# A change to a kernel

A Trainium2 kernel in raw Bass. Each change is traced through the code before it is run; then its result is given, and at the end why.

## The inputs

From the reference program:

~~~python
D_MODEL = 1024
BATCH = 1
SEQ = 256
DEPTH = 2
CHUNK = 64
HEAD_DIM = 64
SWA_HEADS = 8
SWA_KV_HEADS = 2
SWA_GROUP = SWA_HEADS // SWA_KV_HEADS
SWA_WINDOW = 128
SWA_WIN_CHUNKS = (SWA_WINDOW + CHUNK - 1) // CHUNK
RWKV_HEADS = 4
RWKV_W_RANK = 64
RWKV_A_RANK = 64
RWKV_G_RANK = 128
RWKV_GN_EPS = 64e-5
FOX_HEADS = 4
FOX_BLOCK = 128
DSA_HEADS = 4
IDX_HEADS = 4
IDX_DIM = 64
DSA_TOPK_MAX = 256
DSA_BLOCK = 128
D_FF = 2816
N_EXPERTS = 8
TOP_K = 2
D_FF_EXPERT = 1408
N_DENSE = (DEPTH + 1) // 2
N_MOE = DEPTH // 2
N_BRANCHES = 4
DN_ALPHA = (2 * DEPTH) ** 0.25
DN_BETA = (8 * DEPTH) ** -0.25
LN_EPS = 1e-5
ATTN_SCALE = HEAD_DIM ** -0.5
IDX_SCALE = IDX_DIM ** -0.5
IDX_W_SCALE = IDX_HEADS ** -0.5
SWA_Q = SWA_HEADS * HEAD_DIM
SWA_KV = SWA_KV_HEADS * HEAD_DIM
RWKV_W = RWKV_HEADS * HEAD_DIM
FOX_W = FOX_HEADS * HEAD_DIM
DSA_W = DSA_HEADS * HEAD_DIM
MIX_WIDTHS = (SWA_Q, RWKV_W, FOX_W, DSA_W)
MIX_WIDTH = SWA_Q + RWKV_W + FOX_W + DSA_W
D_IN = sum(IN_GROUPS)
def setup_inputs(seed=0):
    out = dict(first_inputs(seed))
    for name, value in second_inputs(seed + 1).items():
        if name != "x":
            out[name + "_2"] = value
    return out
def setup_inputs(seed=0):
    import zlib
    import numpy as np
    out = dict(_drawn_inputs(seed))
    spreads = {}
    factors = {'swa_sinks': 8.0,
     'rwkv_w_up': 8.0,
     'rwkv_a0': 7.995,
     'rwkv_k_k': 8.0,
     'rwkv_k_a': 3.975,
     'rwkv_gn_g': 4.98,
     'rwkv_gn_b': 7.933,
     'gate_bias': 3.769,
     'router_b': 4.769,
     'b_mod_2': 2.89,
     'norm_mix_2': 8.0,
     'moba_q_norm_2': 8.0,
     'moba_k_norm_2': 8.0,
     'moba_out_norm_2': 8.0,
     'diff_q_norm_2': 8.0,
     'diff_k_norm_2': 8.0,
     'diff_lambda_2': 4.545,
     'diff_subln_2': 8.0,
     'norm_ffn_2': 7.114}
    for name, (base, spread) in spreads.items():
        noise = np.random.default_rng([zlib.crc32(name.encode()), seed]).standard_normal(out[name].shape)
        drawn = base * np.exp(spread * noise) if base else spread * noise
        out[name] = __import__('jax').numpy.asarray(drawn.astype(out[name].dtype))
    for name, factor in factors.items():
        out[name] = (out[name] * factor).astype(out[name].dtype)
    return out
~~~

## The kernel

This version passes the check below. Parts that the changes do not touch are left out, as marked.

~~~python
from contextlib import ExitStack, contextmanager
import math
import numpy as np
import concourse.bass as bass
from concourse import mybir
F32 = mybir.dt.float32
U32 = mybir.dt.uint32
I32 = mybir.dt.int32
ALU = mybir.AluOpType
ACT = mybir.ActivationFunctionType
AX = mybir.AxisListType.X
P = 128
D = 1024
KT = D // P
SEQ = 256
NT = SEQ // P
DEPTH = 2
# ... lines 18 to 40 left out
ALPHA = (2 * DEPTH) ** 0.25
# ... lines 42 to 53 left out
RWKV_IN = (3, 4, 5, 6)
# ... lines 55 to 63 left out
HEAD_GAINS = {"moba_q": "moba_q_norm_2", "moba_k": "moba_k_norm_2", "diff_q": "diff_q_norm_2",
# ... lines 65 to 75 left out
        if kind not in self.sems:
# ... lines 77 to 86 left out
    def ready(self, kind, *key, back=0):
        value, looped = self.known.value[(kind, key)] if self.known else (1, False)
        if looped:
            step = self.known.per_turn[kind]
            return self.sem(kind), self.turn * step + (value + self.credit(kind) - back * step)
        return self.sem(kind), value
    @contextmanager
    def turns(self, eng, n, inner=None):
        before = dict(self.count)
# ... lines 96 to 104 left out
        for kind, c in self.count.items():
            if c > before.get(kind, 0):
                self.per_turn[kind] = c - before.get(kind, 0)
def build(nc, a, out, known):
    with ExitStack() as ctx:
        S = Signals(nc, ctx, known)
        made, ready = S.made, S.ready
        def sb(name, shape, dt=F32):
            return ctx.enter_context(nc.sbuf_tensor(name, shape, dt))
        ring = sb("ring", [P, SLOTS, SLOT])
# ... lines 115 to 143 left out
        arena = sb("arena", [P, ARENA])
        psum = ctx.enter_context(nc.psum_tensor("psum", [P, 8, 512], F32))
# ... lines 146 to 196 left out
        mergedT = view(KT, SEQ, at=10 * D)
# ... lines 198 to 202 left out
        number, before = view(WIDE), view(P)
        onehot, ranked, assigned = view(NT, 2, N_EXP), view(NT, 2, N_EXP), view(NT, N_EXP)
        rank, over, code = [view(NT, 2) for _ in range(3)]
# ... lines 206 to 250 left out
        xs = view(NT, D)
# ... lines 252 to 280 left out
        def unit_list(segment):
            kind, l = segment
            if kind == "in":
                w = kview(a["w_in"][l])
                for i in RWKV_IN + FILL_IN:
# ... lines 286 to 313 left out
        def expert_units():
            ks = [a[n][0].rearrange("e (k p) c -> p e k c", p=P) for n in ("exp_w1", "exp_w3")]
            fs = a["exp_w2"][0].rearrange("e (f p) d -> p e f d", p=P)
            for q in range(SETS):
                es_ = slice(SET * q, SET * q + SET)
                for c in range(BLOCKS - 1):
                    for w, src in zip(("w1", "w3"), ks):
                        for kp in range(KT // 2):
                            yield (w, q, c, kp), [(2, 0, 256, src[:, es_, 2 * kp:2 * kp + 2, 256 * c:256 * c + 256])]
                for kp in range(KT // 2):
                    yield ("w13", q, kp), [(2, P * i, P, src[:, es_, 2 * kp:2 * kp + 2, FF - P:FF])
                                           for i, src in enumerate(ks)]
# ... lines 326 to 336 left out
        segments = []
        for l in range(DEPTH):
            segments += [("in", l), ("gate", l), ("out", l), ("ffn1", l) if l == 0 else ("moe", l)]
        for l in range(DEPTH):
            segments += [("in2", l), ("out2", l), ("ffn2", l)]
        def dense_weights(seg, l):
            if seg == "ffn1":
                return a["ffn_w1"][0], a["ffn_w3"][0], a["ffn_w2"][0]
            return a["w_gate_2"][l], a["w_up_2"][l], a["w_down_2"][l]
        def slot_of():
            n = [0]
            def take():
                n[0] += 1
                return (n[0] - 1) % SLOTS
            return take
        def barrier_of(eng):
            n = [0]
            def come():
                n[0] += 1
                eng.drain()
                eng.sem_inc(S.sem("phase_over"), 1)
                eng.wait_ge(S.sem("phase_over"), 4 * n[0])
            return come
        block = ctx.enter_context(nc.Block())
        def gate_place(j):
            return j // 4, j % 4
        @block.sync
# ... lines 364 to 370 stand in the diff
                if len(order) >= SLOTS:
                    sp.wait_ge(*ready("pe_job", "unit", *order[-SLOTS][0]))
                for c0, n, src in parts:
                    k = src.shape[1]
                    if c0 is None:
                        dst = ring[:, slot, 0:k * D].rearrange("p (k c) -> p k c", k=k)
                    else:
# ... lines 378 to 383 stand in the diff
                        load(unit, parts)
                elif seg == "moe":
                    def load_expert_unit(u):
                        slot = x_slots[u % X_SLOTS]
                        for n, c0, w, src in x_units[u][1]:
                            dst = slot.rearrange("p (e k c) -> p e k c", e=SET, k=n)
                            for x_ in range(SET):
                                sp.dma_start(dst[:, x_, :, c0:c0 + w] if n > 1 else dst[:, x_, 0, c0:c0 + w],
                                             src[:, x_]).then_inc(S.sem("x_slot%d" % (u % X_SLOTS)), 16)
                    assert len(order) == BEFORE_MOE
                    for u in range(AHEAD):
                        sp.wait_ge(*ready("pe_job", "unit", *order[u - SLOTS][0]))
                        load_expert_unit(u)
                    sp.wait_ge(*ready("dve", "rounds"))
                    sp.wait_ge(*ready("pe_job", "router"))
                    n_rounds = sp.value_load(rounds_i[0:1, 0:1], min_val=1, max_val=3)
                    n = len(x_units)
                    with S.turns(sp, n_rounds):
                        for u in range(AHEAD, n + AHEAD):
                            if u >= X_SLOTS:
                                sp.wait_ge(*ready("x_pe", "unit", *x_units[u - X_SLOTS][0]))
                            else:
                                sp.wait_ge(*ready("x_pe", "unit", *x_units[u - X_SLOTS + n][0], back=1))
                            load_expert_unit(u % n)
                    sp.wait_ge(*ready("pe_job", "spread", 0, 0))
                    for u in range(AHEAD):
                        sp.wait_ge(S.sem("x_slot%d" % u), x_landed(u, n_rounds))
                    del order[:]
# ... lines 412 to 417 stand in the diff
            sp.wait_ge(S.sem("stored"), 16 * NT)
        @block.gpsimd
        def _(pool):
            barrier = barrier_of(pool)
            def step(ins, *key):
                ins.then_inc(*made("pool", *key))
                pool.wait_ge(S.sem("pool"), S.count["pool"])
            def fill_where(t, pattern, cm, base, fill, op=ALU.not_equal):
                step(pool.affine_select(out=t, in_=t, compare_op=op, fill=fill, base=base,
                                        pattern=pattern, channel_multiplier=cm))
            step(pool.memset(ident[:], 0.0))
            pool.affine_select(out=ident[:], in_=ident[:], compare_op=ALU.not_equal, fill=1.0, base=0,
                               pattern=[[-1, P]], channel_multiplier=1).then_inc(*made("pool", "ident"))
            for t in (block_ones, eye, level, level0):
                step(pool.memset(t[:], 0.0))
            step(pool.memset(ones[:], 1.0))
            step(pool.memset(chunk_gate[:], 1.0))
            step(pool.memset(chunk_gate[:, 0:SEQ:CH], 0.0))
            for i in range(2):
                step(pool.memset(block_ones[HD * i:HD * i + HD, HD * i:HD * i + HD], 1.0))
            step(pool.memset(tri[:], 1.0))
            for p0 in (0, CH):
                ps = slice(p0, p0 + CH)
                fill_where(eye[ps, :], [[-1, CH]], 1, 0, 1.0)
                fill_where(tri[ps, 0, :], [[1, CH]], -1, -1, 0.0, ALU.is_ge)
                fill_where(tri[ps, 1, :], [[1, CH]], -1, 0, 0.0, ALU.is_ge)
                for l in range(6):
# ... lines 445 to 483 left out
                pool.wait_ge(*ready("act", "trig"))
                for i, name in enumerate(("moba_q", "moba_k", "diff_q", "diff_k")):
                    pool.dma_start(turn_g[:, i].rearrange("p a b -> p (a b)"),
                                   a[HEAD_GAINS[name]][l][0:2 * ROPE_HALF].rearrange("(o d) -> o d", o=1)
                                   .broadcast_to([P, 2 * ROPE_HALF])).then_inc(*made("turn_g", l, by=16))
                pool.dma_start(lam_rows[:].rearrange("p i d -> p (i d)"),
                               a["diff_lambda_2"][l].rearrange("i d -> (i d)").rearrange("(o d) -> o d", o=1)
                               .broadcast_to([P, 256])).then_inc(*made("lam_rows", l, by=16))
                if l == 0:
                    pool.wait_ge(*ready("act", "par"))
                    for i in range(DEPTH):
                        q0 = poff["moba_q"][0]
                        for p0 in (0, HD):
                            step(pool.memset(par[p0:p0 + 2 * ROPE_HALF, i, q0:q0 + 4], 1.0))
                        step(pool.tensor_scalar(prm(i, "diff_sub"), prm(i, "diff_sub"), 1.0 - lambda_init(i), None,
                                                ALU.mult))
                pool.wait_ge(*ready("turn_g", l))
                wide = [P, NT, 2, ROPE_HALF]
                for i in range(4):
                    step(pool.tensor_tensor(tabA[:, i], trig_cos[:].unsqueeze(2).broadcast_to(wide),
                                            turn_g[:, i].unsqueeze(1).broadcast_to(wide), ALU.mult))
                    for side in range(2):
                        step(pool.tensor_tensor(tabB[:, i, :, side, :], trig_sin[:, :, side, :],
                                                turn_g[:, i, 1 - side].unsqueeze(1).broadcast_to([P, NT, ROPE_HALF]),
                                                ALU.mult), "tables", l)
            for kind in CREDITED:
                if known:
# ... lines 511 to 516 stand in the diff
                    step(pool.iota(number_i, [[1, WIDE]], base=0, channel_multiplier=0))
                    step(pool.tensor_copy(number[:], number_i))
                    step(pool.memset(before[:], 1.0))
                    pool.affine_select(out=before[:], in_=before[:], compare_op=ALU.is_ge, fill=0.0, base=-1,
                                       pattern=[[1, P]], channel_multiplier=-1).then_inc(*made("pool", "numbers"))
                    turn_tables(0)
                    spread_rows(0)
            pool.wait_ge(*ready("pe_job", "out2", 0, NT - 1))
            fetch_modulation(1)
            turn_tables(1)
            spread_rows(1)
        @block.scalar
        def _(act):
            barrier = barrier_of(act)
            def step(ins, *key):
                ins.then_inc(*made("act", *key))
            def two(v):
                return v.rearrange("p (a b) -> p a b", a=2)
            def dma(dst, src):
                act.dma_start(dst, src).then_inc(*made("param", by=16))
            def load_rows(l, g, b, *key):
                for i, r in enumerate((g, b)):
                    act.dma_start(rows[:, i, :], r.rearrange("(o d) -> o d", o=1).broadcast_to([P, D]))\
                        .then_inc(*made("rows", *key, by=16))
            def keep_mod_rows(l):
                act.wait_ge(*ready("pe_job", "mod_rows", l, 0))
                step(act.copy(mod_rows[0:97, 0:4, :].rearrange("p c f -> p (c f)"),
# ... lines 544 to 550 left out
            def transposed(tag, t):
                act.wait_ge(*ready("pe_job", "xt", *tag, t))
                for j in range(2):
                    step(act.copy(xT[:, 4 * j:4 * j + 4, t * P:t * P + P],
                                  psum[:, 2 * t + j, :].rearrange("p (a b) -> p a b", a=4)), "xt", *tag, t)
# ... lines 556 to 675 left out
            def load_params():
                act.wait_ge(*ready("slot2", "unit", "in", 0, 5))
# ... lines 678 to 680 left out
                with nc.allow_non_contiguous_dma(reason="a few vectors of at most 1024 numbers"):
                    for l in range(DEPTH):
                        for name, n in PARAMS:
                            if name == "r_k":
                                src = a["rwkv_r_k"][l].rearrange("(t h) d -> t (h d)", t=2)
                            elif name in HEAD_GAINS:
                                twice = 1 if name == "diff_sub" else 2
                                src = a[HEAD_GAINS[name]][l].rearrange("(o r d) -> o r d", o=1, r=1)\
                                    .broadcast_to([1, twice, P // twice])
                            elif name == "gate_b":
                                src = a["gate_bias"][l].rearrange("b (t p) -> (b t) p", p=P)
                            else:
                                src = a[colmaj[name]][l].rearrange("(t p) -> t p", p=P)
# ... lines 694 to 697 left out
                            dma(dst, src)
# ... lines 699 to 707 left out
            for l in range(DEPTH):
                if l == 0:
                    transposed(("b1", l), 0)
                    transposed(("b1", l), 1)
# ... lines 712 to 759 left out
                                      psum[:, 4 * g, 0:256]), "U", l, lv, g)
                    fill(l, G[4][lv - 1], (6, 7))
                for c in range(NC):
                    act.wait_ge(*ready("pe_job", "X", l, c))
                    step(act.activation(RS[:, c % 2].rearrange("p h v -> p (h v)"), psum[:, 0, 0:P],
                                        ACT.Copy, scale=-1.0), "RS", l, c)
                    fill(l, G[5][c], (6, 7))
                    act.wait_ge(*ready("pe_job", "SA", l, c))
                    step(act.copy(SA[:, c % 2].rearrange("p h v -> p (h v)"), psum[:, 1, 0:P]), "SA", l, c)
                    act.wait_ge(*ready("pe_job", "Y", l, c))
                    step(act.copy(yv[:, :, c * CH:(c + 1) * CH],
                                  psum[:, 2, 0:2 * CH].rearrange("p (a b) -> p a b", a=2)), "y", l, c)
                act.wait_ge(*ready("pe_job", "var", l))
                step(act.activation(sq[:], psum[:, 5, :].rearrange("p (a b) -> p a b", a=2), ACT.Sqrt,
                                    bias=eps[:, 1:2], scale=1.0 / HD), "gn", l)
                fill(l, G[9], (6,))
                barrier()
                w = kview(a["w_branch"][l])
                act.dma_start(wb_first[:], w[:, 0:5, :]).then_inc(*made("wb", l, by=16))
                act.wait_ge(*ready("dve", "fox_abs", l))
                step(act.activation(fox_t[0:4, 1, :], fox_t[0:4, 1, :], ACT.Exp, scale=-1.0), "fox_exp", l)
                act.wait_ge(*ready("act", "fox_exp", l))
                step(act.activation(fox_t[0:4, 1, :], fox_t[0:4, 1, :], ACT.Ln, bias=1.0), "fox_ln", l)
                fill(l, in_attention(l), (0, 1))
                attention(l)
                barrier()
                act.dma_start(wb_last[:], w[:, 5:10, :]).then_inc(*made("wb", l, by=16))
                fill(l, G[8], (0, 1))
# ... lines 788 to 798 stand in the diff
                if l == 1:
                    act.wait_ge(*ready("dve", "router_gap"))
                    step(act.activation(e2, e2, ACT.Exp), "router_exp")
                if l == 0:
                    act.wait_ge(*ready("dve", "angles"))
                    for side, sign in ((0, -1.0), (1, 1.0)):
                        step(act.activation(trig_sin[:, :, side, :], two(ang[:, 1, :]), ACT.Sin, scale=sign))
                    step(act.activation(trig_cos[:], two(ang[:, 2, :]), ACT.Sin), "trig")
                if l == 0:
                    feed_forward("ffn1", 0)
                else:
                    experts()
# ... lines 811 to 818 stand in the diff
                act.wait_ge(*(ready("dve", "res", l, t) if which == "ffn" else ready("dve", "ln", "ln2", 1, t) if l == 0
                              else ready("dve", "acc", "ffn2", 0, t)))
                step(act.activation(xs[:, t, :], x[:, t, :], ACT.Square, accum_out=ss16[:, t:t + 1]),
                     "ms", which, l, t)
                act.wait_ge(*ready("act", "ms", which, l, t))
                step(act.activation(sd[:, t:t + 1], ss16[:, t:t + 1], ACT.Sqrt, bias=eps[:, 2:3],
                                    scale=1.0 / D), "rms", which, l, t)
            def modulate(which, l, t):
                i = 0 if which == "mix" else 1
                act.wait_ge(*ready("dve", "mod_ready", l))
                act.wait_ge(*ready("pe_job", "xt", which, l, t))
                for k in range(4, KT):
                    step(act.activation(xT[:, k, t * P:t * P + P], psum[:, 2 * t + 1, (k - 4) * P:(k - 4) * P + P],
                                        ACT.Identity, scale=modcol[:, l, 8 + 24 * i + k:9 + 24 * i + k],
                                        bias=modcol[:, l, 24 * i + k:24 * i + k + 1]), "modulated", which, l, t)
            def keep_rows(l):
                for i in range(2):
                    act.wait_ge(*ready("pe_job", "spread", l, i))
                    step(act.copy(grow[:, i, :], psum[:, 4 + 2 * i:6 + 2 * i, :].rearrange("p b f -> p (b f)")),
                         "grow", l, i)
            def square_heads(l, n):
                i = ORDER2[n]
                act.wait_ge(*ready("pe_job", "in2", l, i))
                q = QK.index(i)
                if q >= 2:
                    act.wait_ge(*ready("dve", "headsum", l, QK[q - 2]))
                step(act.activation(tsq[:, q % 2, :], psum[:, n % 2, :], ACT.Square, scale=HD ** -0.5), "sq", l, i)
# ... lines 846 to 991 left out
        def _(pe):
            barrier = barrier_of(pe)
            take = slot_of()
            def job(ins, *key):
                ins.then_inc(*made("pe_job", *key))
            def unit(*key):
                slot = take()
                pe.wait_ge(*ready("slot%d" % slot, "unit", *key))
                return ring[:, slot, :]
            def used(*key):
                S.also("pe_job", "unit", *key)
            def turn(src, tag, t, made_by=None):
                if made_by is not None:
                    pe.wait_ge(*ready("dve", *made_by, t))
                for k in range(KT):
                    ins = pe.transpose(psum[:, 2 * t + k // 4, (k % 4) * P:(k % 4) * P + P],
                                       src[:, t, k * P:k * P + P], ident[:])
# ... lines 1009 to 1049 left out
            def fill(l, n, banks):
                for _ in range(n):
# ... lines 1052 to 1057 left out
                    w = unit(*key)
# ... lines 1059 to 1070 left out
                    used(*key)
# ... lines 1072 to 1083 left out
            def down(key, s, w2, tiles=(0, 1)):
# ... lines 1085 to 1093 left out
                if tiles[-1] == 1:
                    job(ins, "down", *key, s)
                    used(key, "w2", s)
                elif last:
                    job(ins, "sum", *key)
            def first_step(key, hand_over):
                wt = [unit(key, w, 0) for w in ("w1", "w3")]
                for t in range(NT):
                    hand_over(t)
                    for i in range(2):
# ... lines 1104 to 1108 left out
                        if t == 1:
                            job(ins, ("h1", "h3")[i], *key, 0)
                            used(key, ("w1", "w3")[i], 0)
            def dense(key, hand_over):
                first_step(key, hand_over)
                w2 = unit(key, "w2", 0)
                for s in range(1, FFN_STEPS):
                    for i, (w, what, eng) in enumerate((("w1", "silu", "act"), ("w3", "g", "dve"))):
# ... lines 1117 to 1119 left out
                        wt = unit(key, w, s)
# ... lines 1121 to 1123 left out
                        used(key, w, s)
                    if s < FFN_STEPS - 1:
                        down(key, s - 1, w2)
                        w2 = unit(key, "w2", s)
# ... lines 1128 to 1131 left out
                w2_last = unit(key, "w2", last)
# ... lines 1133 to 1137 left out
            def experts():
# ... lines 1139 to 1167 left out
                def spread_unit(key, k0, o, n):
                    slot = xunit(*key)
                    for k2 in range(2):
                        k = k0 + k2
                        for g in range(GROUPS):
                            w0 = (2 * (g * GRP // ROOM) + k2) * 256
# ... lines 1174 to 1177 left out
                def block(q, c, w):
                    for kp in range(KT // 2):
# ... lines 1180 to 1182 left out
                        xjob(ins, "unit", w, q, c, kp)
                    S.also("x_pe", "h1" if w == "w1" else "h3", q, c)
                def last_block(q):
                    c = BLOCKS - 1
                    for kp in range(KT // 2):
# ... lines 1188 to 1190 left out
                        xjob(ins, "unit", "w13", q, kp)
# ... lines 1192 to 1213 left out
                def down_unit(q, d, j):
# ... lines 1215 to 1226 left out
                    xjob(ins, "unit", "w2", q, d, j)
# ... lines 1228 to 1237 left out
                with S.turns(pe, n_rounds):
# ... lines 1239 to 1242 left out
                    for q in range(SETS):
# ... lines 1244 to 1247 left out
                        block(q, 0, "w3")
                        block(q, 1, "w1")
                        turn_block(q, 0)
                        block(q, 1, "w3")
                        block(q, 2, "w1")
                        turn_block(q, 1)
                        block(q, 2, "w3")
                        block(q, 3, "w1")
                        turn_block(q, 2)
                        block(q, 3, "w3")
                        turn_scatter(q)
                        block(q, 4, "w1")
                        turn_block(q, 3)
                        block(q, 4, "w3")
                        last_block(q)
                        for j in range(FT):
                            down_unit(q, 0, j)
                            if j == 2:
                                turn_block(q, BLOCKS - 1)
                            elif j > 2 and q + 1 < SETS:
                                gather_tokens(q + 1, j - 3)
                        for j in range(FT):
                            down_unit(q, 1, j)
                            if j in (2, 4):
                                scatter_rows(q, 0, j // 2 - 1)
                        if q + 1 < SETS:
                            pe.wait_ge(*ready("x_act", "xg", q + 1, KT - 2))
# ... lines 1275 to 1297 stand in the diff
                    pe.wait_ge(*ready("dve", "sm", l, UNITS1[i - 2]))
                q, k = qk_of(kind, hp)
                for h in range(2):
                    hd = 2 * hp + h
                    four = slice(HD * h, HD * h + 4)
                    head = ident[four, HD * h + hd:HD * h + hd + 1]
                    for qt, (k0, nk) in enumerate(KEYS):
                        dst = psum[:, 2 * (i % 2) + h, k0:k0 + nk]
                        ins = pe.matmul(dst, q[hb(h), qt * P:qt * P + P], k[hb(h), 0:nk],
                                        start=True, stop=(kind != "fox"))
                        if kind == "fox":
                            pe.matmul(dst, head.broadcast_to([4, P]), fox_t[four, 1, 0:nk], start=False, stop=False)
                            ins = pe.matmul(dst, fox_t[four, 0, qt * P:qt * P + P], head.broadcast_to([4, nk]),
                                            start=False, stop=True)
                job(ins, "s", l, u)
            def qk_of(kind, hp):
                if kind == "swa":
                    return swa_q[:, hp, :], swa_k[:, hp // 2, :]
                if kind == "fox":
                    return fox_q[:, hp, :], fox_k[:, hp, :]
                return dsa_q[:, hp, :], dsa_k
            def v_of(kind, hp, h, k):
                hd = 2 * hp + h
                if kind == "swa":
                    g = hp // 2
                    return swa_v[:, k, g * HD:g * HD + HD]
                if kind == "fox":
                    return fox_v[:, k, hd * HD:hd * HD + HD]
# ... lines 1326 to 1359 left out
            def project(l, n):
# ... lines 1361 to 1364 left out
                w = unit("in2", l, i)
# ... lines 1366 to 1368 left out
                used("in2", l, i)
# ... lines 1370 to 1423 left out
            def join(l, t, k):
# ... lines 1425 to 1429 left out
                if t == 0 and k % 2 == 0:
                    joined[k // 2] = unit("out2", l, k // 2)
# ... lines 1432 to 1439 left out
                elif t == 1 and k % 2 == 1:
                    job(ins, "out2", l, "row", k // 2)
                if t == 1 and k % 2 == 1:
                    used("out2", l, k // 2)
            joined = {}
            for l in range(DEPTH):
# ... lines 1446 to 1448 left out
                for t in range(NT):
                    if l == 0:
                        pe.wait_ge(S.sem("x_in%d" % t), 16)
                    turn(x, ("b1", l), t, ("ln", "ln2", 0) if l == 1 else None)
                    pe.wait_ge(*ready("act", "xt", "b1", l, t))
                    for n, i in enumerate(RWKV_IN[0:2]):
                        if t == 0:
                            first.append(unit("in", l, i))
# ... lines 1457 to 1462 left out
                        if t == 1:
                            job(ins, "in", l, i)
                            used("in", l, i)
                for i in RWKV_IN[2:4]:
                    w = unit("in", l, i)
# ... lines 1468 to 1470 left out
                    used("in", l, i)
# ... lines 1472 to 1504 left out
                def token_copy(i, g):
                    src = (mix[:, 4:6, :], Bh[:], kh[:])[i]
# ... lines 1507 to 1510 left out
                    for cc in range(2):
                        for ct in range(2):
                            c = 2 * g + cc
                            ins = pe.transpose(psum[0:CH, (3, 7)[g], cc * 256 + ct * P:cc * 256 + ct * P + P],
                                               src[:, ct, c * CH:(c + 1) * CH], ident[:])
# ... lines 1516 to 1608 left out
                barrier()
                fill_in.clear()
                for t in range(NT):
                    ins = pe.transpose(psum[0:4, 2, t * P:t * P + P], forget[:, t, :], ident[:])
                job(ins, "forget", l)
                for qt in range(NT):
                    nk = P * (qt + 1)
                    for h2 in range(2):
                        for h in range(2):
                            ins = pe.matmul(psum[:, 4 + 2 * qt + h, h2 * 256:h2 * 256 + nk],
                                            dsa_qi[hb(h), h2, qt * P:qt * P + P], dsa_ki[hb(h), 0:nk],
                                            start=True, stop=True)
                    job(ins, "idx", l, qt)
                fill(l, in_attention(l), (0, 1))
                for b in (0, 1):
                    if b in fill_in:
                        pe.wait_ge(*ready("act", "filled", l, fill_in[b]))
                pe.wait_ge(*ready("dve", "pick", l, NT - 1))
                attention(l)
                barrier()
                fill_in.clear()
                fill(l, G[8], (0, 1))
                pe.wait_ge(*ready("wb", l))
                for c in range(KT):
                    if c >= 2:
                        pe.wait_ge(*ready("dve", "prod", l, c - 2))
                    for b in range(4):
                        rows_of = (range(0, 4), range(4, 6), range(6, 8), range(8, 10))[b]
                        dst = psum[:, 4 + 2 * (c % 2) + b // 2, (b % 2) * 256:(b % 2) * 256 + 256]
                        for k in rows_of:
# ... lines 1639 to 1655 stand in the diff
                    job(ins, "router")
                    pe.wait_ge(*ready("dve", "router_logits"))
                    experts()
            for l in range(DEPTH):
                if l == 0:
                    spread(0)
                else:
                    turn_mod(1, 3)
                first = []
                for t in range(NT):
                    turn_scaled("mix", l, t)
                    modulated("mix", l, t)
                    for n in range(2):
                        if t == 0:
                            first.append(unit("in2", l, ORDER2[n]))
                        ins = token_tile(psum[:, n, t * 256:t * 256 + 256], first[n], 0, 256, t)
                        if t == 1:
                            job(ins, "in2", l, ORDER2[n])
                            used("in2", l, ORDER2[n])
                if l == 1:
                    spread(1)
                del turned_last[:]
                project(l, 2)
                turn_heads(l, 0)
                project(l, 3)
                turn_heads(l, 1)
                project(l, 4)
# ... lines 1683 to 1748 left out
        def _(dve):
            barrier = barrier_of(dve)
            def step(ins, *key):
                ins.then_inc(*made("dve", *key))
                dve.wait_ge(S.sem("dve"), S.count["dve"])
# ... lines 1754 to 1761 left out
            def norm_sums(src, t, *key):
                for h in range(2):
                    free(dve.bn_stats(stat[:, t, h, :], src[:, t, h * 512:h * 512 + 512]))
                dve.wait_ge(S.sem("dve"), S.count["dve"])
                step(dve.bn_aggr(mv[:, t, :], stat[:, t, :, :].rearrange("p h s -> p (h s)")), "var", *key, t)
            def norm_rows(src, t, *key):
                dve.wait_ge(*ready("act", "sd", *key, t))
                step(dve.reciprocal(rs[:, t:t + 1], sd[:, t:t + 1]))
                step(dve.scalar_tensor_tensor(out=x[:, t, :], in0=src[:, t, :], scalar=mv[:, t, 0:1],
# ... lines 1771 to 1805 left out
            def add_dense(seg, l, t):
                key = (seg, l)
                dve.wait_ge(*(ready("pe_job", "sum", *key) if t == 0 else ready("pe_job", "down", *key, FFN_STEPS - 1)))
                for h in range(2):
                    xh = x[:, t, h * 512:h * 512 + 512]
                    ys = psum[:, 4 + 2 * t + h, :]
                    if seg == "ffn1":
                        step(dve.scalar_tensor_tensor(out=xh, in0=xh, scalar=ALPHA, in1=ys, op0=ALU.mult,
                                                      op1=ALU.add), "acc", *key, t)
                    else:
                        gs = xs[:, t, h * 512:h * 512 + 512]
# ... lines 1817 to 1899 left out
            def angles():
# ... lines 1901 to 1903 left out
                for dst, quarter in ((1, 0.0), (2, 0.25)):
                    src = ang[:, 1, :] if dst == 1 else ang[:, 0, :]
                    if dst == 1:
                        step(dve.tensor_copy(ang[:, 0, :], ang[:, 1, :]))
                        src = ang[:, 0, :]
                    step(dve.tensor_scalar(ang[:, dst, :], src, 1.0 / (2 * math.pi), quarter, ALU.mult, ALU.add))
# ... lines 1910 to 1912 left out
                    step(dve.tensor_tensor(ang[:, dst, :], ang[:, dst, :], src, ALU.add))
# ... lines 1914 to 1957 left out
            def choose(qt, half):
                k0, nk = KEYS[qt]
                rounds_of = TOPK // 16
                for rnd in range(rounds_of * half, rounds_of * (half + 1)):
                    src = picked[:, (rnd - 1) % 2, 0:nk] if rnd else score[:, qt, 0:nk]
                    step(dve.max(m8, src))
                    step(dve.match_replace(picked[:, rnd % 2, 0:nk], m8, src, TAKEN))
# ... lines 1965 to 2060 left out
            for l in range(DEPTH):
# ... lines 2062 to 2154 left out
                barrier()
# ... lines 2156 to 2160 left out
                step(dve.tensor_scalar(fox_t[low, 0, :], fox_t[low, 0, :], 0.0, None, ALU.min))
                dve.wait_ge(*ready("act", "fox_ln", l))
                step(dve.tensor_tensor(fox_t[low, 0, :], fox_t[low, 0, :], fox_t[low, 1, :], ALU.subtract))
                step(dve.memset(fox_t[low, 2, :], 1.0))
                step(dve.tensor_tensor_scan(fox_t[low, 3, :], fox_t[low, 2, :], fox_t[low, 0, :], 0.0, ALU.mult,
                                            ALU.add))
                for i, val in enumerate((1.0 / SCALE, -1.0 / SCALE)):
                    for four in (low, slice(HD, HD + 4)):
                        step(dve.tensor_scalar(fox_t[four, i, :], fox_t[low, 3, :], val, None, ALU.mult), "fox_c", l)
                for qt, (k0, nk) in enumerate(KEYS):
                    dve.wait_ge(*ready("pe_job", "idx", l, qt))
                    for h2 in range(2):
                        for h in range(2):
                            dst = score[:, qt, 0:nk] if h2 + h == 0 else part[:, 0:nk]
                            step(dve.tensor_scalar(dst, psum[:, 4 + 2 * qt + h, h2 * 256:h2 * 256 + nk], 0.0,
                                                   dsa_wi[:, qt, 2 * h2 + h:2 * h2 + h + 1], ALU.max, ALU.mult),
                                 "pick", l, qt)
                            if h2 + h:
                                step(dve.tensor_tensor(score[:, qt, 0:nk], score[:, qt, 0:nk], part[:, 0:nk], ALU.add))
                    step(dve.tensor_tensor(score[:, qt, 0:nk], score[:, qt, 0:nk], mask[:, 2, k0:k0 + nk], ALU.add))
                attention(l)
                barrier()
                for c in range(KT):
                    dve.wait_ge(*ready("act", "sig", l, c))
                    dve.wait_ge(*ready("pe_job", "branch", l, c))
                    for b in range(2):
                        step(dve.tensor_tensor(two(prod[:, c % 2, b, :]), zb[:, 2 * b:2 * b + 2, c, :],
# ... lines 2188 to 2200 stand in the diff
                    residual(t)
                    norm_sums(x, t, "ln1", l)
                    norm_rows(x, t, "ln1", l)
                if l == 1:
                    for t in range(NT):
                        step(dve.tensor_scalar(acc[:, t, :], x[:, t, :], ALPHA, None, ALU.mult))
                    dve.wait_ge(*ready("pe_job", "router"))
                    step(dve.tensor_tensor(logit[:], psum[:, 4, 0:16].rearrange("p (t e) -> p t e", t=NT),
                                           router_b[:].unsqueeze(1).broadcast_to([P, NT, N_EXP]), ALU.add),
                         "router_logits")
                    for t in range(NT):
                        step(dve.max(top8[:, t, :], logit[:, t, :]))
                        step(dve.max_index(idx8[:, t, :].bitcast(U32), top8[:, t, :], logit[:, t, :]))
                    step(dve.tensor_copy(idxf[:], idx8.bitcast(U32)))
                    step(dve.tensor_tensor(e2, top8[:, :, 1], top8[:, :, 0], ALU.subtract), "router_gap")
                    dve.wait_ge(*ready("act", "router_exp"))
                    step(dve.tensor_scalar(wts[:, :, 0], e2, 1.0, None, ALU.add))
                    step(dve.reciprocal(wts[:, :, 0], wts[:, :, 0]))
                    step(dve.tensor_tensor(wts[:, :, 1], wts[:, :, 0], e2, ALU.mult))
                if l == 0:
                    angles()
                    dense(("ffn1", 0))
                    dve.wait_ge(*ready("rows", "ln2", 0))
                    for t in range(NT):
                        add_dense("ffn1", 0, t)
                        norm_sums(x, t, "ln2", 0)
                        norm_rows(x, t, "ln2", 0)
# ... lines 2228 to 2240 left out
            for l in range(DEPTH):
# ... lines 2242 to 2304 left out
                masked(l, 7)
                differ(l, 7)
                out_sums(l, 6)
                norm_outs(l, 6)
                out_sums(l, 7)
                norm_outs(l, 7)
                def residual2(t):
                    dve.wait_ge(*ready("pe_job", "out2", l, t))
                    for h in range(2):
                        hs = slice(h * 512, h * 512 + 512)
                        step(dve.tensor_tensor(xs[:, t, hs], psum[:, 4 * t + h, :], grow[:, 0, hs], ALU.mult))
                        step(dve.tensor_tensor(x[:, t, hs], x[:, t, hs], xs[:, t, hs], ALU.add), "res", l, t)
                for t in range(NT):
                    residual2(t)
                    scaled("ffn", l, t)
                    modulate("ffn", l, t)
                dense(("ffn2", l))
            for t in range(NT):
                add_dense("ffn2", DEPTH - 1, t)
        return S
def lambda_init(l):
    return 0.8 - 0.6 * math.exp(-0.3 * l)
ORDER2 = [0, 2, 4, 1, 3, 5, 6, 8, 10, 7, 9, 11]
V2 = [4, 5, 10, 11]
HEADS2 = [0, 1, 2, 3, 6, 7, 8, 9]
QK = [i for i in ORDER2 if i not in V2]
UNITS1 = [("swa", hp) for hp in range(4)] + [("fox", hp) for hp in range(2)] + [("dsa", hp) for hp in range(2)]
# ... lines 2332 to 2338 stand in the diff
        "w_out", "ln_g", "ln_b", "ffn_w1", "ffn_w3", "ffn_w2", "router_w", "router_b", "exp_w1", "exp_w3",
        "exp_w2", "c_2", "positions_2", "w_mod_2", "b_mod_2", "norm_mix_2", "w_in_2", "moba_q_norm_2",
        "moba_k_norm_2", "moba_out_norm_2", "diff_q_norm_2", "diff_k_norm_2", "diff_lambda_2",
        "diff_subln_2", "w_out_2", "norm_ffn_2", "w_gate_2", "w_up_2", "w_down_2"]
def program(arrays, known, bacc):
    nc = bacc.Bacc("TRN2", target_bir_lowering=False, num_devices=1)
    a = {}
    for name in _INS:
        v = arrays["in_" + name]
        a[name] = nc.dram_tensor("in_" + name, v.shape, mybir.dt.from_np(v.dtype), kind="ExternalInput").ap()
    out = nc.dram_tensor("out_0", (1, SEQ, D), F32, kind="ExternalOutput").ap()
    return nc, build(nc, a, out, known)
def kernel(**inputs):
    import concourse.bacc as bacc
    from concourse.bass_utils import run_bass_kernel_spmd as run
    arrays = {"in_" + name: np.ascontiguousarray(inputs[name]) for name in _INS}
    _, known = program(arrays, None, bacc)
    nc, _ = program(arrays, known, bacc)
    r = run(nc, [arrays], core_ids=[0])
    return r.results[0]["out_0"]
~~~

## The check

Each version is built for the chip and then run in the instruction-level simulator with its race detector on. The run must end, and the outputs must be finite and agree with the reference within bounds. A version can fail by a data race, a semaphore race, a deadlock, NaN or inf, wrong values, a read of memory that it has not written, or a refusal by the build. The simulator fills memory that was never written with NaN and refuses most reads of bytes that still belong to an earlier tile.

## Change 1, to the kernel above

~~~diff
--- before.py
+++ after.py
@@ -364,7 +364,7 @@
         def _(sp):
             take = slot_of()
             order = []
-            for t in range(NT):
+            def load_tokens(t):
                 sp.dma_start(x[:, t, :], a["x"][0, t * P:(t + 1) * P, :]).then_inc(*made("x_in%d" % t, by=16))
             def load(unit, parts):
                 slot = take()
@@ -378,6 +378,7 @@
                         dst = ring[:, slot, :].rearrange("p (k c) -> p k c", k=KT)[:, :, c0:c0 + n]
                     sp.dma_start(dst, src).then_inc(*made("slot%d" % slot, "unit", *unit, by=16))
                 order.append((unit, 0))
+            load_tokens(0)
             for seg, l in segments:
                 if seg in ("ffn1", "ffn2"):
                     for unit, parts in dense_units((seg, l), *dense_weights(seg, l)):
@@ -412,6 +413,8 @@
                 else:
                     for unit, parts in unit_list((seg, l)):
                         load(unit, parts)
+                        if unit == ("in", 0, RWKV_IN[0]):
+                            load_tokens(1)
             for t in range(NT):
                 sp.wait_ge(*ready("dve", "acc", "ffn2", DEPTH - 1, t))
                 sp.dma_start(out[0, t * P:(t + 1) * P, :], x[:, t, :]).then_inc(S.sem("stored"), 16)
@@ -511,6 +514,8 @@
                     pool.sem_inc(S.sem(kind), known.per_turn[kind])
             for b in range(N_BARRIERS):
                 barrier()
+                if (b + 1) % BARRIERS_1 == 0:
+                    pool.wait_ge(*ready("dve", "merged", b // BARRIERS_1, KT - 1))
                 if b == BARRIERS_1 - 1:
                     fetch_modulation(0)
                 if b == 2 * BARRIERS_1 - 1:
@@ -788,11 +793,10 @@
                 act.wait_ge(*ready("act", "filled", l, FILLS - 1))
                 for c in range(KT):
                     step(act.activation(zb[:, :, c, :], zb[:, :, c, :], ACT.Sigmoid), "sig", l, c)
-                barrier()
                 warm_roots("ln1", l)
                 norm_root(0, "ln1", l)
+                transposed(("f1", l), 0)
                 norm_root(1, "ln1", l)
-                transposed(("f1", l), 0)
                 act.wait_ge(*ready("dve", "ln", "ln1", l, NT - 1))
                 load_rows(l, a["ln_g"][l, 1], a["ln_b"][l, 1], "ln2", l)
                 transposed(("f1", l), 1)
@@ -811,8 +815,8 @@
                 if l == 0:
                     warm_roots("ln2", l)
                     norm_root(0, "ln2", l)
+                    transposed(("b1", 1), 0)
                     norm_root(1, "ln2", l)
-                    transposed(("b1", 1), 0)
                     act.wait_ge(*ready("dve", "ln", "ln2", l, NT - 1))
                     transposed(("b1", 1), 1)
             def row_sum(which, l, t):
@@ -1275,23 +1279,25 @@
                             pe.wait_ge(*ready("x_dve", "xg", q + 1, KT - 1))
                     scatter_rows(SETS - 1, 1, 0)
                     scatter_rows(SETS - 1, 1, 1)
-            def out_rows(kind, l, src):
+            def out_rows(l):
                 ws = []
                 for t in range(NT):
                     for k2 in range(4):
                         if t == 0:
-                            ws.append(unit(kind, l, k2))
+                            ws.append(unit("out", l, k2))
                         for i in range(2):
                             k = 2 * k2 + i
+                            if t == 0:
+                                pe.wait_ge(*ready("dve", "merged", l, k))
                             for h in range(2):
-                                ins = pe.matmul(psum[:, 4 + 2 * t + h, :], src[:, k, t * P:t * P + P],
+                                ins = pe.matmul(psum[:, 2 * t + h, :], mergedT[:, k, t * P:t * P + P],
                                                 ws[k2][:, i * D + h * 512:i * D + h * 512 + 512],
                                                 start=(k == 0), stop=(k == KT - 1))
                         if t == NT - 1 and k2 < 3:
-                            job(ins, kind, l, "row", k2)
-                            used(kind, l, k2)
-                    job(ins, kind, l, t)
-                used(kind, l, 3)
+                            job(ins, "out", l, "row", k2)
+                            used("out", l, k2)
+                    job(ins, "out", l, t)
+                used("out", l, 3)
             def scores(l, i, u):
                 kind, hp = u
                 if i >= 2:
@@ -1639,17 +1645,15 @@
                             ins = pe.matmul(dst, (wb_first[:, k] if k < 5 else wb_last[:, k - 5])[:, c * P:c * P + P], oT[:, k, :],
                                             start=(k == rows_of[0]), stop=(k == rows_of[-1]))
                     job(ins, "branch", l, c)
-                barrier()
-                out_rows("out", l, mergedT)
+                out_rows(l)
                 def normalised(t):
                     turn(x, ("f1", l), t, ("ln", "ln1", l))
                     pe.wait_ge(*ready("act", "xt", "f1", l, t))
                 if l == 0:
                     dense(("ffn1", 0), normalised)
                 else:
-                    normalised(0)
-                    normalised(1)
                     for t in range(NT):
+                        normalised(t)
                         for k in range(KT):
                             ins = pe.matmul(psum[:, 4, t * 8:t * 8 + 8], xT[:, k, t * P:t * P + P], router[:, k, :],
                                             start=(k == 0), stop=(k == KT - 1))
@@ -2188,13 +2192,12 @@
                                                two(psum[:, 4 + 2 * (c % 2) + b, :]), ALU.mult), "prod", l, c)
                     step(dve.tensor_tensor(prod[:, c % 2, 0, :], prod[:, c % 2, 0, :], prod[:, c % 2, 1, :], ALU.add))
                     step(dve.tensor_tensor(mergedT[:, c, :], prod[:, c % 2, 0, 0:256], prod[:, c % 2, 0, 256:512],
-                                           ALU.add), "merged", l)
-                barrier()
+                                           ALU.add), "merged", l, c)
                 def residual(t):
                     dve.wait_ge(*ready("pe_job", "out", l, t))
                     for h in range(2):
                         xs = x[:, t, h * 512:h * 512 + 512]
-                        step(dve.scalar_tensor_tensor(out=xs, in0=xs, scalar=ALPHA, in1=psum[:, 4 + 2 * t + h, :],
+                        step(dve.scalar_tensor_tensor(out=xs, in0=xs, scalar=ALPHA, in1=psum[:, 2 * t + h, :],
                                                       op0=ALU.mult, op1=ALU.add))
                 dve.wait_ge(*ready("rows", "ln1", l))
                 for t in range(NT):
@@ -2332,7 +2335,7 @@
 G = [(3, 2), 1, 1, 1, (1, 1, 1, 1, 0), (1, 1, 0, 0), None, (0, 1, 2, 3, 4, 5, 6, 7, 8), 1, 1, 1]
 def in_attention(l):
     return FILLS - (G[0][l] + G[1] + G[2] + G[3] + sum(G[4]) + sum(G[5]) + len(G[7]) + G[8] + G[9] + G[10])
-BARRIERS_1 = 3
+BARRIERS_1 = 2
 N_BARRIERS = DEPTH * BARRIERS_1
 _INS = ["x", "w_in", "swa_sinks", "rwkv_mu", "rwkv_w0", "rwkv_w_up", "rwkv_a0", "rwkv_a_up", "rwkv_g_up",
         "rwkv_k_k", "rwkv_k_a", "rwkv_r_k", "rwkv_gn_g", "rwkv_gn_b", "fox_f_bias", "gate_bias", "w_branch",
~~~

### Trace

1. The hunks in order.
   - SP: the `x` loads split into `load_tokens(0)` before the segments and `load_tokens(1)` after unit `("in", 0, RWKV_IN[0])`; semaphores `x_in0` and `x_in1`.
   - Pool: a wait on `("merged", b // BARRIERS_1, KT - 1)` after each layer's last barrier.
   - ACT: the third barrier is gone; `transposed(("f1", l), 0)` moves before `norm_root(1, ...)`, and `("b1", 1)` likewise.
   - PE: `out_rows(l)` waits per k on `merged`; banks move from `4 + 2 * t + h` to `2 * t + h`; its barrier is gone; the router interleaves with `normalised(t)`.
   - DVE: `merged` is keyed by c, its barrier is gone, and `residual` reads `2 * t + h`.
   - `BARRIERS_1` goes from 3 to 2.

2. Token loads. `RWKV_IN[0]` is 3. `unit_list` starts its "in" loop with `RWKV_IN + FILL_IN`, and PE asks for `unit("in", l, i)`, so the key `("in", 0, 3)` matches what `load` records as `"unit", *unit`. Could PE stall on `x_in1` while SP is stuck before it? SP issues x tile 0, unit 3, then tile 1. No slot wait arises, since `len(order) >= SLOTS` needs a full ring. PE waits `x_in0` >= 16, takes units 3 and 4, then waits `x_in1` >= 16. Each semaphore has one DMA and reaches 16. Layer 1 uses unit `("in", 1, 3)`, which does not match, so there is no reload.

3. Barrier counts. ACT, PE and DVE each keep two printed calls per layer: one before attention and one after. Pool loops over `N_BARRIERS = 4`. The targets are 4, 8, 12, 16 with four engines each. An engine adds to barrier n+1 only after passing `4 * n`, so no early increment satisfies an older target.

4. The pool's wait. b=1 gives `merged, 0, 7`; b=3 gives `merged, 1, 7`; b=0 and b=2 skip. Could it deadlock? DVE reaches `merged, 0, 7` after barrier 2 without needing barrier 3, so the pool is released and then joins. `fetch_modulation(0)` still runs at b=1, and `number`, `before`, `turn_tables(0)` at b=3. In the first build pass `ready` returns 1; in the second, the key exists through `"merged", l, c`. No printed line still uses the short key.

5. What the removed barrier covered for the pool. Its arena writes could overlay `zb`, `prod` or the branch weights. `merged, l, 7` follows `prod` for c=7, which waits `("pe_job", "branch", l, 7)` and `("act", "sig", l, 7)`. All branch matmuls have read `oT`, `wb_first` and `wb_last`, all sigmoids are written, and DVE has read them. DVE's `step` waits for its own completion each time. The same set was finished at the old barrier; `mergedT` was live across it before as well. Covered.

6. PE reading `mergedT`. For t=0, k=0 the wait is `merged, l, 0`; k=1 waits for c=1; k=7 for c=7. The column read, `mergedT[:, k, ...]`, is exactly the one written under c=k. For t=1 no wait is issued, but all eight were passed on the same queue. The DVE increment belongs to the writing `tensor_tensor`.

7. PSUM of `out_rows`. t=0 writes banks 0 and 1, t=1 banks 2 and 3. Who used 0 and 1 last? For bank 0, `fill(l, G[8], (0, 1))`, evacuated by ACT. ACT waits `("act", "filled", l, FILLS - 1)` before the first sigmoid; DVE waits `sig, l, 0` before `prod`; PE waits `merged, l, 0`. So the first write to bank 0 follows the last fill read. Banks 1, 2 and 3 were last used in attention, behind the kept barrier. Meanwhile DVE reads banks 4 to 7 for later c: different banks, so the collision that the Trainium skill's "PSUM — Partial Sum Buffer" describes for two engines in one bank and quadrant does not arise.

8. Accumulation. Start is at k=0 and stop at k=7 for each (t, h), one group per bank, so no start flag clears an open group.

9. `residual` then `turn`. `residual(0)` waits `out, l, 0` and reads banks 0 and 1 while PE may write 2 and 3. `turn(x, ("f1", l), 0, ...)` writes `2 * t + k // 4`, banks 0 and 1, after `ln, ln1, l, 0`, which follows that read. For t=1, banks 2 and 3 follow `ln, ln1, l, 1`. Ordered.

10. Could `first_step` at t=0 hit banks 2 and 3 before `residual(1)` reads them, now that ACT copies tile 0 before `norm_root(1)`? The destination lines are left out. However, `hand_over(1)` transposes into all 512 columns of banks 2 and 3, while `h1` and `h3` are announced only at t=1, so tile 0's results cannot live there. Banks 4 to 7 are free: `merged, 7` implies all `prod` reads. Banks 0 and 1 were copied out by ACT. Each remaining choice holds.

11. ACT order for `f1`. ACT root 0 enables DVE `ln` 0; PE has already issued both `out` groups, so it transposes tile 0; ACT copies it, then takes root 1. DVE's `residual(1)` needs only `out, l, 1`, and its variance does not need the ACT copy. PE's second turn waits `ln` 1. No cycle.

12. ACT order for `b1`. DVE `add_dense(1)` reads banks 6 and 7 after `down`. Earlier, root 1 stood before the tile 0 copy, so PE's projection also followed that read; now it does not. Would the first `in` matmuls, after `xt, b1, 0`, write 6 or 7? Their destinations are left out. Banks 2 and 3 are excluded by the next turn; 4 and 5 are safe, as `ln2` for tile 0 follows their reads, and 0 and 1, as ACT has copied them out. Nothing printed puts them in 6 or 7; this stays a residual risk. For deadlock: PE's `down` is issued before `turn`, so DVE can finish tile 1.

13. Router. Tile 0 matmuls go to bank 4, columns 0 to 7, tile 1 to columns 8 to 15. Tile 0's group is complete before tile 1's start clears bits, and a clear keeps data. ACT's copy of tile 1 goes to other columns of `xT`. DVE reads bank 4 only after job `router`; its last readers before were `prod`, closed by `merged`. `acc`, written after `residual(1)`, follows `out, l, 1`, so an overlay on `mergedT` would be ordered.

14. Remaining ACT work: `warm_roots` starts right after the sigmoids. Its body is left out. `load_rows` still waits `ln, ln1, l, 1`.

15. Weighing: no fault follows from printed lines. The riskiest new access is `out_rows` writing banks 0 and 1 without a barrier, closed by `pe.wait_ge(*ready("dve", "merged", l, k))` through `sig` and `filled`. The unseen projection banks in step 12 keep some chance of a PSUM race. The forecast is a pass.

Verdict before the run: it passes the check (chance of passing: 82 in 100).

### Result

The version passed the check. It also gave the right result on a Trainium2 chip.

## Why change 1 passed

A near version failed with a data race:

~~~text
RaceCondition: Single-core race (core 0)
WRITE(arena) without proper synchronization with prior op WRITE(arena) that updates wb to 16, but this WRITE only waited on wb >= 0. Both are SDMA packets (numbered per (queue, engine) ring, over the whole run, in the order their producers registered them): prior is packets on HWDGE queue of Activation (qActDynamicHW) engines 0,1,2,3,4,5,6,7,8,9,10,11,12,13,14,15 (#52 on engine 0); current is packets on SWDGE queue 0 (qPoolDynamic) engines 0,1,2,3,4,5,6,7,8,9,10,11,12,13,14,15 (#0 on engine 0): different DMA queues, and nothing but a waited semaphore orders packets across queues. Remedy: wait  [cut]
[cut]
~~~

From that version to this one:

~~~diff
--- before.py
+++ after.py
@@ -515,4 +515,6 @@
             for b in range(N_BARRIERS):
                 barrier()
+                if (b + 1) % BARRIERS_1 == 0:
+                    pool.wait_ge(*ready("dve", "merged", b // BARRIERS_1, KT - 1))
                 if b == BARRIERS_1 - 1:
                     fetch_modulation(0)
~~~

The weak place is Pool's entry to `fetch_modulation(0)`. In layer 0, ACT issues the `wb_first[:]` load between its two barriers, and PE waits `ready("wb", l)` only after the second. ACT's barrier arrival drains ACT but does not wait on `wb`. With `BARRIERS_1 = 2`, that second barrier alone lets Pool go on while the load may still be in flight.

The new line is `pool.wait_ge(*ready("dve", "merged", b // BARRIERS_1, KT - 1))`. It closes the gap by a chain: `merged` for c=7 follows DVE's wait on `branch` for c=7, which PE signals after its `wb` wait and all branch matmuls. The loads have then landed and been read, and `sig` for c=7 is done too. Before the change the third barrier gave the same chain, since PE joined it after the branch matmuls.

The near version lacks only this `if` and wait. Its message names an arena write on ACT's queue that takes `wb` to 16, which fits the first `wb_first` load, against Pool's SWDGE packet #0, which waited only on wb >= 0. That packet is likely in `fetch_modulation(0)`, whose body is left out. The rule comes from the message: only a waited semaphore orders packets across queues. "DMA: Bandwidth & Descriptors" in the Trainium skill likewise names the completion semaphore as the author's ordering.

The trace in hindsight. The forecast was right. Step 5 decided it: it asked what the removed barrier covered for Pool's arena writes and followed `merged` for c=7 back to `branch` and `wb_first`. It stopped at PE's reads and did not name PE's `wb` wait, which is what proves the load has landed. Step 15 ranked the `out_rows` writes to banks 0 and 1 as riskiest, while the near version broke at Pool's entry. Steps 10 and 12 rested on left-out matmul destinations; the pass shows no race reported there in the simulator, and the correct chip result adds one run without visible harm. Step 14 left `warm_roots` open, and the pass reports nothing against it.

To carry over. When a barrier is removed, check each engine that reuses shared bytes after the remaining one, DMA loads in flight included, and follow its new wait back to a wait on that load's completion semaphore.
